# A change to a kernel

A Trainium2 kernel in Tile. Each change is traced through the code before it is run; then its result is given, and at the end why.

## The inputs

From the reference program:

~~~python
D_MODEL = 1024
BATCH = 1
SEQ = 1024
DEPTH = 1
DEC_BATCH = 8
DEC_SEQ = 1
PAST_LEN = 8192
PAGE_SIZE = 128
RMS_EPS = 1e-6
SC_DIM = D_MODEL
SC_WIDTH = 3
SSM_D_INNER = 2 * D_MODEL
SSM_HEAD_DIM = 64
SSM_HEADS = SSM_D_INNER // SSM_HEAD_DIM
SSM_STATE = 128
SSM_GROUPS = 4
SSM_CONV = 4
SSM_CHUNK = 128
SSM_CONV_DIM = SSM_D_INNER + 2 * SSM_GROUPS * SSM_STATE
MEM_LEN = 256
ATTN_HEADS = 4
ATTN_HEAD_DIM = D_MODEL // ATTN_HEADS
ATTN_DIM = ATTN_HEADS * ATTN_HEAD_DIM
N_BRANCHES = 3
FFN_HIDDEN = ((8 * D_MODEL // 3 + 255) // 256) * 256
IN_SIZES = (SC_DIM, SC_DIM, SC_DIM, SSM_D_INNER, SSM_CONV_DIM, SSM_HEADS, ATTN_DIM, N_BRANCHES * D_MODEL)
IN_COLS = sum(IN_SIZES)
kernel_name = 'hybrid_gated_conv_ssd_memattn_step'
~~~

The reference program's inputs, by name, type and shape:

~~~text
x_prompt: float32 [1, 1024, 1024]
x_sample: float32 [8, 1, 1024]
mem_prompt: float32 [1, 256, 1024]
cache_mem_k: float32 [1, 8, 256, 4, 256]
cache_mem_v: float32 [1, 8, 256, 4, 256]
state_conv: float32 [1, 8, 2, 1024]
state_ssm_conv: float32 [1, 8, 3, 3072]
state_ssm: float32 [1, 8, 32, 64, 128]
norm_mix_w: float32 [1, 1024]
w_in: float32 [1, 1024, 12320]
sc_conv_w: float32 [1, 3, 1024]
w_sc_out: float32 [1, 1024, 1024]
ssm_conv_w: float32 [1, 4, 3072]
ssm_conv_b: float32 [1, 3072]
ssm_dt_bias: float32 [1, 32]
ssm_a_log: float32 [1, 32]
ssm_d: float32 [1, 32]
ssm_norm_w: float32 [1, 2048]
w_ssm_out: float32 [1, 2048, 1024]
norm_mem_w: float32 [1, 1024]
w_mem_k: float32 [1, 1024, 1024]
w_mem_v: float32 [1, 1024, 1024]
w_attn_o: float32 [1, 1024, 1024]
w_merge_o: float32 [1, 1024, 1024]
norm_ffn_w: float32 [1, 1024]
w_ffn_gate: float32 [1, 1024, 2816]
w_ffn_up: float32 [1, 1024, 2816]
w_ffn_down: float32 [1, 2816, 1024]
norm_final_w: float32 [1024]
~~~

## The kernel

This version passes the check below. Parts that the changes do not touch are left out, as marked.

~~~python
from collections import deque
from contextlib import ExitStack, nullcontext
import concourse.bass as bass
import concourse.tile as tile
from concourse import mybir
from concourse.masks import make_identity
from concourse._compat import with_exitstack
F32 = mybir.dt.float32
F32R = mybir.dt.float32r
AF = mybir.ActivationFunctionType
ALU = mybir.AluOpType
AX = mybir.AxisListType
PSUM = bass.MemoryType.PSUM
DRAM = bass.MemoryType.DRAM
P = 128
D = 1024
T = 1024
NS = 8
TT = T + NS
# ... lines 20 to 23 left out
KD = D // P
# ... lines 25 to 34 left out
C_SCB, C_SCC, C_SCX, C_Z, C_XBC, C_DT, C_Q, C_G = 0, 1024, 2048, 3072, 5120, 8192, 8224, 9248
@with_exitstack
def tile_kernel(ctx: ExitStack, tc, a, o):
    nc = tc.nc
    V, S, G, PE, SY = nc.vector, nc.scalar, nc.gpsimd, nc.tensor, nc.sync
# ... lines 40 to 59 left out
    def flat(ps):
        return ps[:, :, :CW]
    def t3(t, lo=0):
        return t[:, lo : lo + TT].rearrange("p (n c) -> p n c", n=NCH)
# ... lines 64 to 102 left out
    class Step:
        def __init__(self, src, name, run):
            self.src, self.name, self.run = src, name, run
        def __call__(self):
            self.run()
    def run_next(*queues):
        q = [f for d in queues for f in d]
        (queues[0] or queues[-1]).popleft()
        if len(q) > 1 and isinstance(q[1], Step):
# ... lines 112 to 122 left out
    def ev_tile(name, shape=(P, TT + 4), dt=F32):
        return ev.tile(list(shape), dt, tag="ev", name=name)
# ... lines 125 to 130 left out
    pend = deque()
    def tick():
        if pend:
            f = pend.popleft()
            if f is not None:
                f()
    def flush():
        while pend:
            tick()
    pace = [3, 0.0]
    seam, owed = [], []
    def gemm(w, acts, name, width=P, off=0):
        hi, lo = w
        ps = mm_ps(name)
        nk = len(acts)
        n = int(pace[0] + pace[1])
        pace[1] += pace[0] - n
# ... lines 148 to 164 left out
    def wblock(w, col):
        return w[:, col : col + P].rearrange("(k p) c -> p k c", p=P)
# ... lines 167 to 174 left out
    def st_raw(src, name):
        raw = wp.tile([P, 1024], F32, tag="raw", name=name)
        in_turn("raw", SY.dma_start(raw.rearrange("p (k c) -> p k c", k=KD), src))
# ... lines 178 to 227 left out
    def strassen(src1, src2, forms, nm, sums, outs, early=None, after_t3=None, ready=None, hook=None):
# ... lines 229 to 235 left out
        o11, o12, o21, o22 = outs()
# ... lines 237 to 288 left out
    xT_d = dram("xT_d", [KD, P, TT])
# ... lines 290 to 292 left out
    gt_d = dram("gt_d", [24, P, TT])
    mg_d = dram("mg_d", [KD, P, TT])
    yr_d = dram("yr_d", [KD, P, TT])
    yg_d = dram("yg_d", [KD, P, TT])
# ... lines 297 to 299 left out
    x2_d = dram("x2_d", [KD, P, TT])
# ... lines 301 to 313 left out
    w_in = a["w_in"][0]
# ... lines 315 to 320 left out
    xn = [(act_tile("ah", f"xnh{k}"), act_tile("al", f"xnl{k}")) for k in range(KD)]
    xw = [act_tile(("ah", "al")[k % 2], f"xw{k}", F32) for k in range(KD)]
    ps_dt, ps_b0 = mm_ps("ps_dt"), mm_ps("ps_B0")
    with tc.tile_pool(name="p0", bufs=1) as p0:
# ... lines 325 to 355 left out
        ps = sm_ps("ps_prm")
# ... lines 357 to 361 left out
        w_dt = weights(wblock(w_in, C_DT), "wdt")
        w_b0 = weights(wblock(w_in, C_XBC + 16 * P), "wB0")
# ... lines 364 to 401 left out
        def first_products(g3, k):
# ... lines 403 to 405 left out
            for ps, (wh, wl) in ((ps_dt, w_dt), (ps_b0, w_b0)):
                PE.matmul(ps[:, g3, :CW], wh[:, ks], ah[:, cw], start=(k == 0), stop=False)
                PE.matmul(ps[:, g3, :CW], wh[:, ks], al[:, cw], start=False, stop=False)
                PE.matmul(ps[:, g3, :CW], wl[:, ks], ah[:, cw], start=False, stop=(k == KD - 1))
# ... lines 410 to 412 left out
        for g3 in range(3):
            c, n_all = span(g3)
            for k in range(KD):
# ... lines 416 to 425 left out
        for k in range(KD):
# ... lines 427 to 456 left out
    V.tensor_scalar(t3(dtr), flat(ps_dt)[:HEADS], bias, None, op0=ALU.add)
# ... lines 458 to 465 left out
        ps = sm_ps("ps_dtT")
# ... lines 467 to 491 left out
        ps = sm_ps("ps_ac")
# ... lines 493 to 515 left out
            hs = slice(g * HPG, (g + 1) * HPG)
            for d, t in ((ac_d, act_), (ea_d, eat_)):
                SY.dma_start(d[g].rearrange("c h p -> h c p"), t[hs].rearrange("h (c p) -> h c p", p=P))
    def dt_sample():
        esm = pd_.tile([NS, HEADS], F32, tag="esm", name="esm")
        S.activation(esm, da[:NS, 8, :], AF.Exp)
        exp2 = pd_.tile([16, 2], F32, tag="exp2", name="exp2")
        SY.dma_start(exp2, a["ssm_d"].rearrange("l (t two) -> (l t) two", two=2))
        ex = pd_.tile([16, 2, 64], F32, tag="ex", name="ex")
        V.tensor_copy(ex, bc(exp2.unsqueeze(2), [16, 2, 64]))
        ps = sm_ps("ps_ex")
        for i in range(4):
            exs = pd_.tile([NS, 1024], F32, tag="wide", bufs=2, name=f"exs{i}")
            val = dtT[:NS, 8, :] if i < 2 else esm
            hv = val[:, (i % 2) * 16 : (i % 2) * 16 + 16]
            V.tensor_copy(exs.rearrange("b (h r) -> b h r", r=64), bc(hv.unsqueeze(2), [NS, 16, 64]))
            for j in range(8):
                PE.transpose(
                    ps[:, (i * 8 + j) * NS : (i * 8 + j + 1) * NS], exs[:, j * P : (j + 1) * P], ident[:NS, :NS]
                )
        PE.transpose(ps[:, 256:272], ex.rearrange("t a b -> t (a b)"), ident[:16, :16])
        V.tensor_copy(dts.rearrange("p t b -> p (t b)"), ps[:, :128])
        V.tensor_copy(es.rearrange("p t b -> p (t b)"), ps[:, 128:256])
        V.tensor_copy(dpar, ps[:, 256:272])
    def proj(col, name):
        return gemm(weights(wblock(w_in, col), "w" + name), xn, "ps_" + name)
    def conv(acc, u, hist, key, ct, nt, taps, bias):
        w = [par(key, j * nt + ct) for j in range(taps)]
        hv = hist[:, ct, :].rearrange("p (b j) -> p b j", j=taps - 1)
        ap_s = acc[:, T:TT]
        if bias is None:
            S.activation(acc[:, :T], u[:, 0:T], AF.Copy, scale=w[0])
            V.tensor_scalar(ap_s, hv[:, :, 0], w[0], None, op0=ALU.mult)
        else:
            S.activation(acc[:, :T], u[:, 0:T], AF.Identity, scale=w[0], bias=bias)
            V.tensor_scalar(ap_s, hv[:, :, 0], w[0], bias, op0=ALU.mult, op1=ALU.add)
        for j in range(1, taps - 1):
            V.scalar_tensor_tensor(acc[:, :T], u[:, j : j + T], w[j], acc[:, :T], op0=ALU.mult, op1=ALU.add)
            V.scalar_tensor_tensor(ap_s, hv[:, :, j], w[j], ap_s, op0=ALU.mult, op1=ALU.add)
        j = taps - 1
        V.scalar_tensor_tensor(acc[:, :TT], u[:, j : j + TT], w[j], acc[:, :TT], op0=ALU.mult, op1=ALU.add)
    def sc_pairs(ct):
        accs = []
        for i in (ct, ct + 1):
            o = []
            def outs(i=i, o=o):
                o.extend([pa_["u"](f"c{i}"), pa_["u"](f"su{i}")])
                u = o[1][:, 2 : 2 + TT]
                return o[0][:, HS[0]], o[0][:, HS[1]], None, u[:, HS[1]]
            pa = strassen(
                wblock(w_in, C_SCC + i * P), wblock(w_in, C_SCX + i * P), xforms, f"C{i}", pa_["s"], outs
            )
            c, u = o
            G.memset(u[:, 0:2], 0.0)
            ux = u[:, 2 : 2 + TT]
            V.scalar_tensor_tensor(h3(ux[:, HS[0]]), pa, -1.0, h3(c[:, HS[0]]), op0=ALU.mult, op1=ALU.mult)
            V.tensor_mul(ux[:, HS[1]], ux[:, HS[1]], c[:, HS[1]])
            G.tensor_copy(tail_sc[:, 0, :, i], u[:, T : T + 10])
            acc = ev_tile(f"sacc{i}")
            conv(acc, u, h_sc, "scw", i, 8, 3, None)
            accs.append(acc)
        o = []
        pend.extend([steps.popleft() for _ in range(2)])
        def outs():
            o.extend([pa_["u"](f"b{ct}"), pa_["u"](f"b{ct + 1}")])
            return o[0][:, HS[0]], o[0][:, HS[1]], None, o[1][:, HS[1]]
        pa = strassen(
            wblock(w_in, C_SCB + ct * P), wblock(w_in, C_SCB + (ct + 1) * P), xforms, f"B{ct}", pa_["s"], outs
        )
        a1, a2 = (t[:, :TT] for t in accs)
        V.tensor_mul(a1, a1, o[0][:, :TT])
        SY.dma_start(sc_d[ct], a1)
        V.scalar_tensor_tensor(h3(a2[:, HS[0]]), pa, -1.0, h3(a2[:, HS[0]]), op0=ALU.mult, op1=ALU.mult)
        V.tensor_mul(a2[:, HS[1]], a2[:, HS[1]], o[1][:, HS[1]])
        SY.dma_start(sc_d[ct + 1], a2)
    def q_step(i):
        def s():
            ps = proj(C_Q + i * P, f"q{i}")
            t = ev_tile(f"q{i}")
            S.copy(t3(t), flat(ps))
# ... lines 596 to 608 stand in the diff
        acc = ev_tile("a" + name)
        conv(acc, u, h_xc, "xcw", ct, 24, 4, par("scb", ct))
        S.activation(acc[:, :TT], acc[:, :TT], AF.Silu)
        if ct < 16:
            G.tensor_tensor(dts[:, ct, :], acc[:, T:TT], dts[:, ct, :], op=ALU.mult)
        else:
            G.tensor_copy(bcs[:, ct % 4, :, ct // 20], acc[:, T:TT])
        S.dma_start(xs_d[ct], acc[:, :TT])
    def xbc_tile(ct, name, ps=None, w=None):
        if ps is None:
            ps = gemm(w, xn, "ps_" + name)
        u = ev_tile("u" + name)
        S.copy(t3(u, 3), flat(ps))
        xbc_conv(ct, u, name)
    def xbc_pair(c1, c2, after_t3=None):
        us = []
        def outs():
            us.extend([pa_["u"](f"u{c1}"), pa_["u"](f"u{c2}")])
            return us[0][:, 3 : 3 + HT], us[0][:, 3 + HT : 3 + TT], None, us[1][:, 3 + HT : 3 + TT]
        pa = strassen(
            wblock(w_in, C_XBC + c1 * P), wblock(w_in, C_XBC + c2 * P), xforms, f"X{c1}", pa_["s"], outs,
            after_t3=after_t3,
        )
        xbc_conv(c1, us[0], f"x{c1}")
        S.activation(h3(us[1][:, 3 : 3 + HT]), pa, AF.Copy, scale=-1.0)
        xbc_conv(c2, us[1], f"x{c2}")
    def z_step(i):
        ps = proj(C_Z + i * P, f"z{i}")
        t = ev_tile(f"z{i}")
        S.activation(t3(t), flat(ps), AF.Silu)
        S.dma_start(zs_d[i], t[:, :TT])
    def plain_pair(col, dst, i, nm, func, hook=None, after_t3=None):
        os = []
        def outs():
            os.extend([pa_["u"](f"{nm}{i}"), pa_["u"](f"{nm}{i + 1}")])
            return os[0][:, HS[0]], os[0][:, HS[1]], None, os[1][:, HS[1]]
        pa = strassen(
            wblock(w_in, col + i * P), wblock(w_in, col + (i + 1) * P), xforms, f"{nm}{i}", pa_["s"], outs,
            hook=hook, after_t3=after_t3,
        )
        S.activation(os[0][:, :TT], os[0][:, :TT], func)
        S.dma_start(dst[i], os[0][:, :TT])
        S.activation(os[1][:, HS[1]], os[1][:, HS[1]], func)
        S.activation(h3(os[1][:, HS[0]]), pa, func, scale=-1.0)
        S.dma_start(dst[i + 1], os[1][:, :TT])
    def z_pair(i, hook=None):
        plain_pair(C_Z, zs_d, i, "Z", AF.Silu, hook)
    def gate_pair(i, after_t3=None):
        plain_pair(C_G, gt_d, i, "G", AF.Sigmoid, None, after_t3)
    ssd = ExitStack()
    pool = {}
    def b3(t, n):
        return t.rearrange("p (a b) -> p a b", a=n)
    def sp_tile(shape, tag, name, bufs=2, at="ssd"):
        return pool[at].tile(shape, F32, tag=tag, bufs=bufs, name=name)
    def bc_rows():
        ps = sm_ps("psbc")
        PE.transpose(ps[: 8 * NS, :P], bcs.rearrange("p g b w -> p (g b w)"), ident)
        t = ev_tile("bcr", (8 * NS, P))
        S.copy(t, ps[: 8 * NS, :P])
        SY.dma_start(bc_d.rearrange("g b w p -> (g b w) p"), t)
    def s_rows(t, g, b):
        h = t[0, b, g * HPG : (g + 1) * HPG]
        return h.rearrange("h p n -> (h p) n").rearrange("(t q) n -> q t n", q=P)
    samp = {}
    def s_load(p):
        g, b = divmod(2 * p, NS)
        if p % 2 == 0:
            samp["r"] = ev_tile(f"sr{p}")
            rows_ = bc_d[g, b : b + 4].rearrange("b w p -> (b w p)")
            SY.dma_start(samp["r"][:, :1024], rows_.unsqueeze(0).to_broadcast([P, 1024]))
        samp[p] = act_tile(("ah", "al")[p % 2], f"st{p}", F32), samp["r"]
        for i in range(2):
            SY.dma_start(b3(samp[p][0][:, 512 * i : 512 * i + 512], 4), s_rows(a["state_ssm"], g, b + i))
    def s_step(n):
        g, b = divmod(n, NS)
        t, r = samp[n // 2]
        st = b3(t[:, 512 * (n % 2) : 512 * (n % 2) + 512], 4)
        rb, rc = (r[:, 256 * (n % 4) + P * w : 256 * (n % 4) + P * w + P] for w in range(2))
        for i in range(4):
# ... lines 689 to 715 left out
    def with_steps(n, pair):
        assert not pend
        pend.extend([steps.popleft() for _ in range(n)])
        pair()
        assert not pend
    def ssd_pieces(g, xg, bcg, hold):
# ... lines 722 to 785 left out
            py = sm_ps("py" + nm)
# ... lines 787 to 796 left out
        def third(c):
# ... lines 798 to 804 left out
            else:
                s_new = state["next"]
                ins = V.tensor_tensor(s_new, pss, s_new, op=ALU.add)
# ... lines 808 to 920 left out
    pend.extend([None, dt_softplus, dt_sums, dt_rows, dt_sample])
# ... lines 922 to 962 left out
    w_c0 = weights(wblock(w_in, C_XBC + 20 * P), "wC0")
# ... lines 964 to 974 left out
    memT = [
        (pm.tile([P, KD, P], F32R, tag=f"mh{m}", name=f"memh{m}"), pm.tile([P, KD, P], F32R, tag=f"ml{m}", name=f"meml{m}"))
        for m in range(2)
    ]
    mem_sb = []
    def mem_load():
        for m in range(2):
            t = ev_tile(f"mem{m}", (P, D))
            SY.dma_start(t, a["mem_prompt"][0, m * P : (m + 1) * P, :])
            mem_sb.append(t)
    def mem_rms():
        for m in range(2):
            junk = memT[m][0].rearrange("p k c -> p (k c)")
            S.activation(junk, mem_sb[m], AF.Square, accum_out=mst[:, m : m + 1])
        rsqrt(pm, mrs, mst, D, [P, 2], "m")
        for m in range(2):
            V.tensor_scalar(mem_sb[m], mem_sb[m], mrs[:, m : m + 1], None, op0=ALU.mult)
    def mem_t(m, half):
        hi, lo = memT[m]
        ps = sm_ps(f"ps_mt{m}{half}")
        for k4 in range(4):
            k = half * 4 + k4
            PE.transpose(ps[:, k4 * P : (k4 + 1) * P], mem_sb[m][:, k * P : (k + 1) * P], ident)
        for k4 in range(4):
            k = half * 4 + k4
            pk = ps[:, k4 * P : (k4 + 1) * P]
            S.activation(hi[:, k, :], pk, AF.Copy, scale=par("mem", k))
            V.scalar_tensor_tensor(
                lo[:, k, :], pk, par("mem", k), f32(hi)[:, k, :], op0=ALU.mult, op1=ALU.subtract
            )
    pss_kv = []
    def kv_block(j, q):
        wname, oname, scr = (("w_mem_k", "mk", k_d), ("w_mem_v", "mv", v_d))[j // 4]
        c = slice((j % 4) * 256, (j % 4 + 1) * 256)
        if q == 0:
            pss_kv[:] = [sm_ps(f"ps_kv{j}{m}") for m in range(2)]
        wh, wl = weights(
            a[wname][0, q * 512 : (q + 1) * 512, c].rearrange("(k p) c -> p k c", p=P), f"wkv{j}{q}"
        )
        for k4 in range(4):
            k = q * 4 + k4
            ks = slice(k4 * 256, (k4 + 1) * 256)
            for m, (mh, ml) in enumerate(memT):
                pm_ = pss_kv[m][:, :256]
                PE.matmul(pm_, mh[:, k, :], wh[:, ks], start=(k == 0), stop=False)
                PE.matmul(pm_, ml[:, k, :], wh[:, ks], start=False, stop=False)
                PE.matmul(pm_, mh[:, k, :], wl[:, ks], start=False, stop=(k == KD - 1))
        if q == 0:
            return
        t = ev_tile(f"kv{j}", (P, 2, 256))
        for m in range(2):
            S.copy(t[:, m, :], pss_kv[m][:, :256])
        S.dma_start(o[oname][0, 0].rearrange("(m p) h d -> p m (h d)", p=P)[:, :, c], t)
        S.dma_start(scr[:, :, c].rearrange("m p c -> p m c"), t)
    mem_load()
    pend.extend([None, mem_rms, None])
    pend.extend(lambda m=m: [mem_t(m, half) for half in range(2)] for m in range(2))
    pend.extend(lambda j=j, q=q: kv_block(j, q) for j in range(8) for q in range(2))
    z_step(1)
    def plain3():
        for kt in range(4):
            split_to(*xforms["T3"][kt], raw3[kt // 2][:, HS[kt % 2]])
    mm_stack.close()
    mm_stack = ExitStack()
    st_stack = ExitStack()
    pst[0] = st_stack.enter_context(tc.tile_pool(name="pst1", bufs=1, space=PSUM))
    for i in (2, 4, 6, 8, 10, 12):
        z_pair(i, plain3 if i == 2 else None)
    flush()
    mem_stack.close()
    pxa = pa_stack.enter_context(tc.tile_pool(name="pxa", bufs=1, side="right"))
    pa_["u"] = lambda nm: pxa.tile([P, TT + 4], F32, tag="u", bufs=3, name=nm)
    pa_["s"] = lambda nm: pxa.tile([P, 1024], F32, tag="s", name=nm) if nm[-1] == "a" else ev_tile(nm, (P, 1024))
    for i in (17, 18, 19):
        xbc_pair(i, i + 4)
    bc_rows()
    s_slots()
    for i in range(4):
        xbc_pair(4 * i, 4 * i + 1)
        with_steps(3 if i else 0, lambda: gate_pair(4 * i))
        xbc_pair(4 * i + 2, 4 * i + 3)
        with_steps(3, lambda: gate_pair(4 * i + 2))
        sc_pairs(2 * i)
# ... lines 1058 to 1063 stand in the diff
    pend.append(lambda: b12s.extend(again(rb)))
    groups = [([], [], {}) for _ in range(GROUPS)]
    def load_group(g):
        xg, bcg, _ = groups[g]
        for i, part in ((16, "ah"), (20, "al")):
            t = act_tile(part, f"bc{i}{g}", F32)
            SY.dma_start(t, xs_d[i + g])
            bcg.append(t)
        for i in range(4):
            t = act_tile(("ah", "al")[i % 2], f"x{g}{i}", F32)
            SY.dma_start(t, xs_d[g * 4 + i])
            xg.append(t)
    def plain():
        loaded["wq0"] = load_raw(wblock(w_in, C_Q), "wq0")
# ... lines 1078 to 1084 stand in the diff
    pmm[0] = mm_stack.enter_context(tc.tile_pool(name="pmm1", bufs=2, space=PSUM))
    for name in ("ssr", "ssd", "ssy"):
        pool[name] = ssd.enter_context(tc.tile_pool(name=name, bufs=2, side="right"))
# ... lines 1088 to 1095 stand in the diff
        t = ev_tile(f"in0{k}")
        SY.dma_start(t[:, :TT], src[k])
        ahead.append(t)
    def out_in(src):
        acts[:] = split
        split.clear()
        for k in range(len(acts), KD):
            if not ahead:
                out_load(src, k)
            acts.append(split_act(ahead.popleft()[:, :TT], f"b0{k}"))
    def out_ahead(src):
        for k in range(2):
            out_load(src, k)
        def between(k):
            if k > 1:
                split.append(split_act(ahead.popleft()[:, :TT], f"b0{k - 2}"))
                out_load(src, k)
        seam.append(between)
    def out_part(i, m, w, src, nxt):
        nm = f"{i}{m}"
        if m == 0:
            out_in(src)
        if i != 1:
            gt = ev_tile(f"gt{nm}")
            SY.dma_start(gt[:, :TT], gt_d[(0, 8, 8)[i] + m])
        if i == 2:
            t = ev_tile(f"yr{nm}")
            SY.dma_start(t[:, :TT], yr_d[m])
        if m == KD - 1:
            out_ahead(nxt)
        ps = gemm(weights(wblock(w, m * P), f"wo{nm}"), acts, f"po{nm}")
        if i == 0:
            V.tensor_mul(t3(gt), flat(ps), t3(gt))
            owed.append(lambda: SY.dma_start(mg_d[m], gt[:, :TT]))
        elif i == 1:
            t = ev_tile(f"yr{nm}")
            S.copy(t3(t), flat(ps))
            S.dma_start(yr_d[m], t[:, :TT])
        else:
            V.tensor_tensor(t3(t), flat(ps), t3(t), op=ALU.add)
            V.tensor_mul(t[:, :TT], t[:, :TT], gt[:, :TT])
            owed.append(lambda: SY.dma_start(yg_d[m], t[:, :TT]))
    split = []
    outs = deque()
    ins = ((sc_d, a["w_sc_out"][0]), (yb_d, a["w_ssm_out"][0, 0:D]), (yb_d[8:16], a["w_ssm_out"][0, D : 2 * D]), (at_d, None))
    for i, (src, w) in enumerate(ins[:3]):
        outs.extend(
            Step(
                wblock(w, m * P), f"wo{i}{m}",
                lambda i=i, m=m, w=w, src=src, nxt=ins[i + 1][0]: out_part(i, m, w, src, nxt),
            )
            for m in range(KD)
        )
    for g in range(GROUPS):
        xg, bcg, hold = groups[g]
        pieces = ssd_pieces(g, xg, bcg, hold)
        if g > 0:
            pend.extend([lambda g=g: load_group(g), None])
        pend.extend(pieces[:-3])
# ... lines 1155 to 1161 stand in the diff
        run_next(fillers, outs)
    assert not fillers
    q_rows()
    flush()
    ssd.close()
    ph1.close()
    def conv_state(tl, q, w, op_, os_, pads):
        n = w * 8
        t = ev_tile(f"cs{w}_{q}", (n, P))
        ps = sm_ps(f"pcs{w}_{q}")
        PE.transpose(ps[:n, :P], tl[:, q].rearrange("p j i -> p (j i)"), ident)
        S.copy(t, ps[:n, :P])
        c = slice(q * 8 * P, (q + 1) * 8 * P)
        S.dma_start(op_[:, c].rearrange("j (i c) -> j i c", c=P), t[: pads * 8, :])
        S.dma_start(os_[:, c].rearrange("b (i c) -> b i c", c=P), t[pads * 8 :, :])
    states = [lambda: conv_state(tail_sc, 0, 10, o["p_conv"][0, 0], o["s_conv"][0, :, 1, :], 2)]
    for q in range(3):
        states.append(lambda q=q: conv_state(tail_xc, q, 11, o["p_xconv"][0, 0], o["s_xconv"][0, :, 2, :], 3))
    att_stack = ExitStack()
    at = att_stack.enter_context(tc.tile_pool(name="att", bufs=2))
    if True:
        kTh = at.tile([P, KD, MEM], F32R, tag="kTh", bufs=1, name="kTh")
        kTl = at.tile([P, KD, MEM], F32R, tag="kTl", bufs=1, name="kTl")
        vh = at.tile([P, 2, D], F32R, tag="vh", bufs=1, name="vh")
        vl = at.tile([P, 2, D], F32R, tag="vl", bufs=1, name="vl")
        o_s = at.tile([P, 8, NS], F32, tag="o_s", bufs=1, name="o_s")
        sc_s = at.tile([P, 2, NS, AH], F32, tag="sc_s", bufs=1, name="sc_s")
        pTs = at.tile([P, 2, NS * AH], F32, tag="pTs", bufs=1, name="pTs")
        def kv_in(m):
            vv = ev_tile(f"vv{m}", (P, D))
            SY.dma_start(vv, v_d[m])
            S.copy(vh[:, m, :], vv)
            V.tensor_sub(vl[:, m, :], vv, f32(vh)[:, m, :])
            kk = ev_tile(f"kk{m}", (P, D))
            SY.dma_start(kk, k_d[m])
            for half in range(2):
                ps = sm_ps(f"pskT{m}{half}")
                for i in range(4):
                    k = half * 4 + i
                    PE.transpose(ps[:, i * P : (i + 1) * P], kk[:, k * P : (k + 1) * P], ident)
                kh = kTh[:, half * 4 : half * 4 + 4, m * P : (m + 1) * P]
                S.copy(kh, b3(ps, 4))
                V.tensor_sub(kTl[:, half * 4 : half * 4 + 4, m * P : (m + 1) * P], b3(ps, 4), kh.bitcast(F32))
        qbs = {}
        kcs = {}
        def s_query(b):
            qbs[b] = at.tile([P, D], F32, tag="qb", bufs=1, name=f"qb{b}")
            SY.dma_start(qbs[b], qs_d[b : b + 1, :].to_broadcast([P, D]))
        def s_keys(b, m):
            kcs[b, m] = at.tile([P, D], F32, tag="kc", name=f"kc{b}{m}")
            SY.dma_start(kcs[b, m], a["cache_mem_k"][0, b, m * P : (m + 1) * P].rearrange("m h d -> m (h d)"))
        def s_scores(b, m):
            kc = kcs.pop((b, m))
            for h in range(AH):
                c = slice(h * 256, (h + 1) * 256)
                with tc.issue_after(slot[0]):
                    V.scalar_tensor_tensor(
                        kc[:, c], kc[:, c], 1.0, qbs[b][:, c], op0=ALU.mult, op1=ALU.mult,
                        accum_out=sc_s[:, m, b, h : h + 1],
                    )
        def softmax(pr, src, n, npart, name):
            mxs = at.tile([P, 4], F32, tag="mx", name="mx" + name)
            mx, sm = mxs[:, :2], mxs[:, 2:]
            sv = b3(src, n)
            V.tensor_reduce(mx[:npart, :n], sv, axis=AX.X, op=ALU.max)
            ins = V.tensor_scalar(mx[:npart, :n], mx[:npart, :n], -1.0 / 16.0, None, op0=ALU.mult)
            for i in range(n):
                S.activation(
                    pr[:, i, :], sv[:, i, :], AF.Exp, scale=1.0 / 16.0, bias=mx[:npart, i : i + 1],
                    accum_out=sm[:npart, i : i + 1],
                )
            V.reciprocal(sm[:npart, :n], sm[:npart, :n])
            for i in range(n):
                V.tensor_scalar(pr[:, i, :], pr[:, i, :], sm[:npart, i : i + 1], None, op0=ALU.mult)
            return ins.ins
        s_hold = {}
        def s_softmax():
            ps = sm_ps("pss_sc")
            for m in range(2):
                PE.transpose(
# ... lines 1242 to 1276 left out
            for i in range(8):
                PE.transpose(ps[:, i * NS : (i + 1) * NS], t[:, i * P : (i + 1) * P], ident[:NS, :NS])
            V.tensor_copy(o_s.rearrange("p t b -> p (t b)"), ps[:, :64])
            SY.dma_start(at_d[:, :, T:TT].rearrange("t p b -> p t b"), o_s)
        heads = {}
        slot = [None]
        def a_load(h):
            qt = []
            for i in range(2):
                t = ev_tile(f"qT{h}{i}")
                SY.dma_start(t[:, :TT], q_d[2 * h + i])
                qt.append(split_act(t[:, :TT], f"q{h}{i}"))
            heads[h] = [qt, [], {}]
        def a_scores(h, l2):
            qt = heads[h][0]
            nm = f"{h}_{l2}"
            ps = sm_ps("psa" + nm)
            for i in range(2):
                ls = slice((l2 * 2 + i) * P, (l2 * 2 + i + 1) * P)
                po = ps[:, i * MEM : (i + 1) * MEM]
                for dk in range(2):
                    qh, ql = qt[dk]
                    kh, kl = kTh[:, 2 * h + dk, :], kTl[:, 2 * h + dk, :]
                    PE.matmul(po, qh[:, ls], kh, start=(dk == 0), stop=False)
                    PE.matmul(po, qh[:, ls], kl, start=False, stop=False)
                    PE.matmul(po, ql[:, ls], kh, start=False, stop=(dk == 1))
            pr = at.tile([P, 2, MEM], F32, tag="pr", bufs=3, name="pr" + nm)
            heads[h][2][l2] = pr
            slot[0] = softmax(pr, ps, 2, P, nm)
        def a_probs(h, l2):
            if l2 == 0:
                heads[h][1] = [(act_tile("ah", f"pTh{h}{m}"), act_tile("al", f"pTl{h}{m}")) for m in range(2)]
            pr = heads[h][2].pop(l2)
            ps = sm_ps(f"psp{h}_{l2}")
            for m in range(2):
                for i in range(2):
                    PE.transpose(
                        ps[:, (m * 2 + i) * P : (m * 2 + i + 1) * P], pr[:, i, m * P : (m + 1) * P], ident
                    )
            c = slice(l2 * 256, (l2 + 1) * 256)
            for m in range(2):
                ph, pl = heads[h][1][m]
                pv = ps[:, m * 256 : (m + 1) * 256]
                S.copy(ph[:, c], pv)
                V.tensor_sub(pl[:, c], pv, f32(ph)[:, c])
        def a_out(h, dk):
            ot = ev_tile(f"ot{h}{dk}")
            ds = slice(h * 256 + dk * P, h * 256 + (dk + 1) * P)
            for n in range(2):
                c = slice(n * 512, (n + 1) * 512)
                ps = sm_ps(f"psv{h}{dk}{n}")
                for m in range(2):
                    ph, pl = heads[h][1][m]
                    PE.matmul(ps, vh[:, m, ds], ph[:, c], start=(m == 0), stop=False)
                    PE.matmul(ps, vh[:, m, ds], pl[:, c], start=False, stop=False)
                    PE.matmul(ps, vl[:, m, ds], ph[:, c], start=False, stop=(m == 1))
                S.copy(ot[:, c], ps)
            S.dma_start(at_d[2 * h + dk, :, :T], ot[:, :T])
        pieces = [[(kv_in, 0)], [(kv_in, 1), (a_load, 0)], [], []]
        for h in range(AH):
            for l2 in range(LAG + 4):
                late = [(a_probs, h, l2 - LAG)] if l2 >= LAG else []
                pieces.append(late + ([(a_scores, h, l2)] if l2 < 4 else []))
            if h + 1 < AH:
                pieces.append([(a_load, h + 1)])
            pieces.append([(a_out, h, 0)])
            pieces.append([(a_out, h, 1)])
        for b in range(NS):
            at_ = 3 + 5 * b
            for i, fs in enumerate(
                ([(s_query, b), (s_keys, b, 0)], [(s_keys, b, 1)], [], [(s_scores, b, 0)], [(s_scores, b, 1)])
            ):
                pieces[at_ + i].extend(fs)
        def run(fs):
            for f, *args in fs:
                f(*args)
        pieces = [lambda fs=fs: run(fs) for fs in pieces]
        pieces += [s_softmax, lambda: s_values(0), s_probs, None]
        for b in range(NS):
            pieces += [lambda b=b: s_out(b), None]
# ... lines 1357 to 1366 stand in the diff
        outs.append(Step(wblock(a["w_attn_o"][0], 0), "wo30", None))
        while len(outs) > 1:
            run_next(outs)
    def big(name):
        return ph2.tile([P, TT], F32, tag="big", bufs=8, name=name)
    merged = []
    out_in(at_d)
    for m in range(KD):
        w = weights(wblock(a["w_attn_o"][0], m * P), f"wo3{m}")
        if m + 1 < KD:
            loaded[f"wo3{m + 1}"] = load_raw(wblock(a["w_attn_o"][0], (m + 1) * P), f"wo3{m + 1}")
        merged.append(big(f"mg{m}"))
        SY.dma_start(merged[m], mg_d[m])
        yg = ev_tile(f"yg{m}")
        SY.dma_start(yg[:, :TT], yg_d[m])
        gt = ev_tile(f"gt3{m}")
        SY.dma_start(gt[:, :TT], gt_d[16 + m])
        ps = gemm(w, acts, f"po3{m}")
        V.tensor_add(merged[m], merged[m], yg[:, :TT])
        V.tensor_mul(t3(gt), flat(ps), t3(gt))
        V.tensor_add(merged[m], merged[m], gt[:, :TT])
    aux_stack = ExitStack()
    auxp = aux_stack.enter_context(tc.tile_pool(name="aux", bufs=3))
    def aux(name):
        return auxp.tile([P, TT], F32, tag="aux", name=name)
    mg = [split_act(merged[m], f"mgs{m}") for m in range(KD)]
    x2 = [None] * KD
    rfs = [None, None]
    def norm_half(half, sq):
        rfs[half] = ev_tile(f"rf{half}")
        t = rfs[half]
        starts = [n * HC + c for n in range(2) for c in (0, P, HC - P)]
        ps = sm_ps(f"psf{half}")
        for i, c in enumerate(starts):
            PE.matmul(ps[:, i : i + 1], sq[:, c : c + P], ones[:, 0:1], start=True, stop=True)
        r, v = t[:, 600:606], t[:, 606:612]
        s_ = t[:, 612:618]
        V.tensor_scalar(v, ps[:, :6], 1.0 / D, EPS, op0=ALU.mult, op1=ALU.add)
        S.activation(s_, v, AF.Sqrt)
        V.reciprocal(r, s_)
        V.tensor_mul(s_, r, r)
        V.scalar_tensor_tensor(s_, v, -0.5, s_, op0=ALU.mult, op1=ALU.mult)
        V.scalar_tensor_tensor(r, s_, 1.5, r, op0=ALU.add, op1=ALU.mult)
        for n in range(2):
            ps = sm_ps(f"psr{half}{n}")
            for i in range(3):
                c = starts[i]
                PE.transpose(ps[:, c : c + P], bc(r[:, 3 * n + i : 3 * n + i + 1], [P, P]), ident)
            S.copy(t[:, n * HC : (n + 1) * HC], ps[:, :HC])
    def normed(m, half):
        t = x2[m][:, HS[half]]
        V.scalar_tensor_tensor(t, t, par("ffn", m), rfs[half][:, :HT], op0=ALU.mult, op1=ALU.mult)
        return t
    forms = {}
    fx = {}
    def form(f, kt, src):
        if kt % 2 == 0:
            mk = fx.get(f) or (lambda part, nm: act_tile(part, nm, shape=(P, 2, HT)))
            pair = (mk("ah", f"{f}{kt}h"), mk("al", f"{f}{kt}l"))
            forms.setdefault(f, []).extend(tuple(t[:, i, :] for t in pair) for i in range(2))
        split_to(*forms[f][kt], src)
    def form_first(kt):
        form("B11", kt, normed(kt, 0))
    def form_second(kt):
        form("B21", kt, normed(kt + 4, 0))
    for half in range(2):
        sq = ev_tile(f"sq{half}")
        for m in range(KD):
            xt = aux(f"xT{half}{m}")
            SY.dma_start(xt[:, :HT], xT_d[m][:, HS[half]])
            wh, wl = weights(wblock(a["w_merge_o"][0], m * P), f"wm{half}{m}")
            ps = mm_ps(f"pm{half}{m}")
            for k, (ah, al) in enumerate(mg):
                if k in (0, 3, 6):
                    tick()
                ks = slice(k * P, (k + 1) * P)
                for i, (wt, x) in enumerate(((wh, ah), (wh, al), (wl, ah))):
                    for n in range(2):
                        PE.matmul(
                            ps[:, n, :HC], wt[:, ks], x[:, half * HT + n * HC : half * HT + (n + 1) * HC],
                            start=(k == 0 and i == 0), stop=(k == KD - 1 and i == 2),
# ... lines 1448 to 1458 left out
        if half == 0:
            pend.extend([None, None] + [lambda sq=sq: norm_half(0, sq)] + [None])
            for kt in range(4):
                pend.extend([lambda kt=kt: form_first(kt), None, lambda kt=kt: form_second(kt), None])
# ... lines 1463 to 1474 left out
    for i, (nm, j) in enumerate((("g", 0), ("u", 0), ("g", 2), ("u", 2), ("g", 4), ("u", 4))):
# ... lines 1476 to 1481 left out
        blocks.append(
            (wblock(ffn[nm], j * P), f"{nm}{j}", lambda nm=nm, j=j: ev_tile(f"{nm}{j}e")[:, :TT], keep)
# ... lines 1484 to 1490 left out
    g0 = st_sums(wblock(ffn["g"], 0), wblock(ffn["g"], P), "g0", ev_sums)
# ... lines 1492 to 1506 left out
    def hidden_pair(nm, j):
        o = []
        e = early.get((nm, j))
        def outs():
# ... lines 1511 to 1519 left out
        pa = strassen(
            wblock(src, j * P), wblock(src, (j + 1) * P), forms, f"{nm}{j}",
            ev_sums, outs, e, ready=g0 if (nm, j) == ("g", 0) else None,
# ... lines 1523 to 1553 left out
    def down(js, hs):
        nk = len(js)
        for m in range(KD):
# ... lines 1557 to 1568 left out
            V.tensor_tensor(t3(x2[m]), flat(ps), t3(x2[m]), op=ALU.add)
    hs[0], hs[1], hs[2] = hidden(0), hidden(1), hidden(2)
    for m in range(KD):
# ... lines 1572 to 1611 left out
    ):
        w = c1 - c0
        for m0 in range(0, KD, 3):
            ms = range(m0, min(m0 + 3, KD))
# ... lines 1616 to 1627 left out
_INS = [
    "x_prompt", "x_sample", "mem_prompt", "cache_mem_k", "cache_mem_v", "state_conv", "state_ssm_conv", "state_ssm",
    "norm_mix_w", "w_in", "sc_conv_w", "w_sc_out", "ssm_conv_w", "ssm_conv_b", "ssm_dt_bias", "ssm_a_log", "ssm_d",
# ... lines 1631 to 1638 left out
def kernel(**inputs):
# ... lines 1640 to 1645 left out
    arrays, ins, outs = {}, {}, {}
    for name in _INS:
        x = _np.ascontiguousarray(inputs[name])
        arrays[f"in_{name}_dram"] = x
        ins[name] = nc.dram_tensor(f"in_{name}_dram", x.shape, _mybir.dt.from_np(x.dtype), kind="ExternalInput").ap()
    for name, shape in _OUTS:
        outs[name] = nc.dram_tensor(f"out_{name}_dram", shape, F32, kind="ExternalOutput").ap()
    with _tile.TileContext(nc) as tc:
        tile_kernel(tc, ins, outs)
    r = _run(nc, [arrays], core_ids=[0])
    return tuple(r.results[0][f"out_{name}_dram"] for name, _ in _OUTS)
~~~

## The check

Each version is built for the chip and then run in the instruction-level simulator with its race detector on. The run must end, and the outputs must be finite and agree with the reference within bounds. A version can fail by a data race, a semaphore race, a deadlock, NaN or inf, wrong values, a read of memory that it has not written, or a refusal by the build. The simulator fills memory that was never written with NaN and refuses most reads of bytes that still belong to an earlier tile. Tile gives a tile its slot at its first write; tiles of one tag take their slots in the order in which the code first writes them, while other ready work may be reordered; a deadlock over slots is found when the kernel is built.

## Change 1, to the kernel above

~~~diff
--- before.py
+++ after.py
@@ -596,13 +596,6 @@
             G.tensor_copy(qs[:, i, :], t[:, T:TT])
             S.dma_start(q_d[i], t[:, :TT])
         return [Step(wblock(w_in, C_Q + i * P), f"wq{i}", s)]
-    def gate_step(i):
-        def s():
-            ps = proj(C_G + i * P, f"g{i}")
-            t = ev_tile(f"g{i}")
-            S.activation(t3(t), flat(ps), AF.Sigmoid)
-            S.dma_start(gt_d[i], t[:, :TT])
-        return [Step(wblock(w_in, C_G + i * P), f"wg{i}", s)]
     def xbc_conv(ct, u, name):
         G.memset(u[:, 0:3], 0.0)
         G.tensor_copy(tail_xc[:, ct // 8, :, ct % 8], u[:, T : T + 11])
@@ -1058,6 +1051,8 @@
     with_steps(3, lambda: z_pair(14))
     with_steps(2, lambda: gate_pair(16))
     assert not steps
+    gate_pair(18)
+    gate_pair(20)
     rb = ev_tile("rb")
     SY.dma_start(rb[:, :TT], r_d.to_broadcast([P, TT]))
     b12s = []
@@ -1078,7 +1073,7 @@
         load_group(0)
         for kt in range(4):
             split_to(*xforms["T3"][kt], b12s[kt // 2][:, HS[kt % 2]])
-    gate_pair(18, plain)
+    gate_pair(22, plain)
     st_stack.close()
     pa_stack.close()
     ch_stack.close()
@@ -1088,8 +1083,6 @@
     fillers = deque()
     for i in range(8):
         fillers.extend(q_step(i))
-    for i in range(20, 24):
-        fillers.extend(gate_step(i))
     acts = []
     ahead = deque()
     def out_load(src, k):
@@ -1155,7 +1148,7 @@
         pend.append(lambda g=g, hold=hold: [z_load(g, t, hold) for t in range(2)])
         pend.extend(pieces[-3:])
         pend.extend(z_pieces(g, xg, hold) + [None] + group_norm(g, xg, hold))
-    pace[0] = len(pend) / (len(fillers) + KD)
+    pace[:] = len(pend) / (len(fillers) + KD + 2) + 1e-6, 0.0
     while fillers or pend:
         if len(fillers) == 1:
             out_ahead(sc_d)
@@ -1357,10 +1350,10 @@
         pend.extend(pieces)
         pend.extend(states)
         pend.extend([None, s_back])
-        pace[0] = 5
+        pace[:] = len(pend) / (len(outs) - 1) + 1e-6, 0.0
         while pend:
             run_next(outs)
-        pace[0] = 3
+        pace[:] = 3, 0.0
         att_stack.close()
         ph2 = ctx.enter_context(tc.tile_pool(name="ph2", bufs=1))
         assert not pend
~~~

### Trace

1. The hunks, in order.
 - Hunk 1 removes `gate_step`, which had one `gemm`, one `ev` tile and one write of `gt_d[i]` per gate tile.
 - Hunk 2 adds `gate_pair(18)` and `gate_pair(20)` before `rb`. They touch pool tag "u", the "s" sums, `xforms`, the `pst1` PSUM and `gt_d[18..21]`.
 - Hunk 3 makes the pair that carries `plain` number 22, writing `gt_d[22]` and `gt_d[23]`.
 - Hunk 4 drops four fillers, leaving eight `q_step`s.
 - Hunk 5 sets `pace` to `len(pend) / (len(fillers) + KD + 2) + 1e-6` and clears its carry.
 - Hunk 6 sets `pace` for attention from `len(pend) / (len(outs) - 1)`, then resets it to 3 with no carry.

2. Hunk 1: does any name still need `gate_step`? The only printed call is the loop `for i in range(20, 24)`, which hunk 4 removes. No printed wait belonged to it, since Tile places the semaphores. Closed.

3. Columns and indices of the new pairs. Pair 22 reads blocks `C_G + 22 * P` and `C_G + 23 * P`. The last starts at 9248 + 2944 = 12192 and ends at 12320. `IN_COLS` is 3072 + 2048 + 3072 + 32 + 1024 + 3072 = 12320, so it fits exactly. `gt_d` has 24 planes, and 16 to 23 are now written by pairs 16, 18, 20 and 22, each once. The readers are `gt_d[(0, 8, 8)[i] + m]`, planes 0 to 15, and `gt_d[16 + m]` near the end, so every plane read has an earlier writer.

4. Are the Strassen operands intact in pairs 18 and 20? `plain` destroys one: `split_to(*xforms["T3"][kt], b12s[kt // 2][:, HS[kt % 2]])` overwrites the T3 form with the plain quadrant that `xn` needs. It is called only through `after_t3`, now of pair 22. Pairs 18 and 20 pass no `after_t3` and precede it, so all three pairs see the true T3. `z_pair(2, plain3)` used another hook much earlier, and pairs 0 to 16 already ran after it with the same forms. After pair 22 the only users of `xn` are the eight `q_step`s, which need the plain form and get it. Gates 20 to 23 no longer need it. Closed by the position of `plain`.

5. `b12s` must hold its tiles when `plain` indexes them. `pend.append(lambda: b12s.extend(again(rb)))` stands after pairs 18 and 20 and before pair 22. Only pair 22 can tick it, just as only pair 18 could before. Had the append come before the added pairs, `again` would have been ticked in pair 18, but it is not. The inside of `strassen` is left out, yet the call that ticks and then calls `plain` has the same form.

6. Do the added pairs run properly with `pend` empty? `with_steps` ends in `assert not pend`, and `tick` begins with `if pend:`. A pair with nothing queued already occurs: `with_steps(3 if i else 0, ...)` with i = 0 runs `gate_pair(0)` that way. The "u" ring has 3 slots and each pair writes two, while earlier pairs' tiles end their lives at `S.dma_start(dst[i + 1], ...)`, which is earlier in code. So a "u" tile can wait only on instructions already written. The PSUM pool is still open, because `st_stack.close()` follows pair 22. `pa_stack` likewise closes afterwards.

7. `plain` loads `loaded["wq0"]`, and the first filler is named `wq0`. That order is unchanged. In the loop `run_next` forms `q = [f for d in queues for f in d]`, so after `wq7` comes `outs[0]`, named `wo00`. The prefetch lines are left out, but they take whatever `q[1]` is, and `outs` holds Steps. `out_ahead(sc_d)` fires when one filler remains, now `wq7`. Its seam splits `b0{k-2}` inside that gemm, the last use of `xn`, as gate 23 was before. The old slots are released by matmuls of that same gemm.

8. Hunk 5 by hand. There are 8 fillers, so the divisor is 18: q 0 to 7, `out_part(0, 0..7)`, then `out_part(1, 0)` and `out_part(1, 1)`. With L pieces the first trip takes int(L/18). The carry keeps the fractions, and trip 18 brings the sum to L + 0.000018, hence L. The 1e-6 outweighs rounding. The tuple assignment to `pace[:]` keeps two entries. The tick positions in `gemm` are left out, so whether n about a ninth larger than before is always delivered cannot be counted. If some were not, the loop would merely take more `outs`.

9. The new overlap: part 1 now begins while `pend` still holds SSD work. Does it read `yb_d` before that is written? `out_ahead(yb_d)` runs in `out_part(0, 7)`, trip 16, when 15/18 of L, about 83 percent, has been ticked. It and `between` read planes 0 to 7 through `out_load(src, k)`. Pieces are queued group by group, each ending in `group_norm(g, xg, hold)`. The norm's body is left out, but the group's channel tiles are `g * 4 + i`, so planes 0 to 7 would come from groups 0 and 1, done at about half of L. Planes 8 to 15 are first loaded in `out_part(1, 7)`, six trips after trip 18, with `pend` long drained and `flush()` passed. Closed, given that numbering.

10. Can the slots lock in that overlap? At the seam in trip 16, each new `b0` pair follows the matmuls that release the old pair. `ahead` keeps about two `ev` tiles, beside one `gt`. The same seam stood in trip 12 of 20 for `sc_d` and trip 20 for `yb_d`, also among SSD pieces, and it now meets them at trips 8 and 16. The `ev` and `act` buffer counts, and the tiles that `z_load` and the norm hold, are left out, so this stays a possible deadlock rather than a found one. `out_part(1, 0)` splits the last two `ahead` tiles into `b06` and `b07` before its gemm, and adds one short-lived `yr` tile after it.

11. Hunk 6 by hand. With 10 of 24 outs used, 14 remain and the divisor is 13. The largest index written is 3 + 35 + 4 = 42, so at least 43 pieces exist. LAG of 3 gives 4 + 4 × 9 + 3 = 43. Adding 4, 16, 4 states and 2 makes 69. 69/13 is 5.3077: trip 1 ticks 5, trip 4 ticks 6 (the sum reaches 21.23), and trip 13 reaches 69.000013, that is 69.

12. The danger here is the last Step, `out_part(2, 7)`, which calls `out_ahead(at_d)`. `at_d[:, :, T:TT]` is written by one of the last pieces, so reading it with `pend` non-empty would take unwritten columns. The while loop drains within the 13 Steps that precede it, then `assert not pend`, and only then does the appended `wo30` let that Step run. A leftover would need gemm to drop ticks at n = 6. The old loop's `pace` was fractional too, so fractions are no new kind of value. The `- 1` in the divisor is what keeps this Step out.

13. After that, `pace[:] = 3, 0.0` gives integer ticks again, and the carry cannot leak into later gemms. DRAM `yr_d[m]` is written in part 1 and read in part 2, in code order, which Tile orders.

14. No certain fault was found. The riskiest new access is the load of `yb_d` in trip 16 while SSD pieces remain, closed by the group-by-group queue and the six further trips before planes 8 to 15. Next come the `at_d` read, closed by the `len(outs) - 1` divisor, and unseen slot counts, where a deadlock would be the first failure. The forecast is that the version passes.

Verdict before the run: it passes the check (chance of passing: 79 in 100).

### Result

The version passed the check. It also gave the right result on a Trainium2 chip.

## Why change 1 passed

A near version produced NaN or inf:

~~~text
NonfiniteError: at_d_90 has 1024 nan elements, 0.7751937984496124%
~~~

From that version to this one:

~~~diff
--- before.py
+++ after.py
@@ -1149,5 +1149,5 @@
         pend.extend(pieces[-3:])
         pend.extend(z_pieces(g, xg, hold) + [None] + group_norm(g, xg, hold))
-    pace[0] = len(pend) / (len(fillers) + KD + 2)
+    pace[:] = len(pend) / (len(fillers) + KD + 2) + 1e-6, 0.0
     while fillers or pend:
         if len(fillers) == 1:
@@ -1351,8 +1351,8 @@
         pend.extend(states)
         pend.extend([None, s_back])
-        pace[0] = 5
+        pace[:] = len(pend) / (len(outs) - 1) + 1e-6, 0.0
         while pend:
             run_next(outs)
-        pace[0] = 3
+        pace[:] = 3, 0.0
         att_stack.close()
         ph2 = ctx.enter_context(tc.tile_pool(name="ph2", bufs=1))
~~~

The change moves two more `out_part`s into the SSD loop, so attention starts with 14 Steps left where it had 16. The last of them, `out_part(2, 7)`, calls `out_ahead(nxt)` on `at_d`, while the sample columns `at_d[:, :, T:TT]` are written late in `pend` (likely by `s_back`, whose header is left out). All pieces must therefore be ticked in the 13 Steps before it. `pace[:] = len(pend) / (len(outs) - 1) + 1e-6, 0.0` sizes the rate to exactly that, and the cleared carry and the 1e-6 guard the rounding.

The near version kept `pace[0] = 5`. The largest index in `pieces[at_ + i]` forces at least 43 entries, hence at least 69 pieces in `pend`. Thirteen Steps at 5 tick 65, so `while pend` runs `out_part(2, 7)` too, and its load comes before the store in code. The message fits: 1024 NaN at 0.775 percent means 132096 elements, one plane of 128 × 1032, with 128 × 8 unwritten. Before the change 16 Steps remained, and with 69 pieces 14 sufficed. The rule comes from code and message: Tile orders a DRAM load only after stores already written in the code.

The trace in hindsight. Step 12 decided it: it named the `at_d` read by the last Step and the `- 1` that keeps this Step out, which is the near version's failure. Step 14 ranked the `yb_d` load first and this second; the near run shows that the second is the one that broke. The counts hold on recounting: 10 of 24 outs used, 14 left, 43 and 69 pieces, 5.3077 a trip. `LAG` is not printed, but index 42 forces it to at least 3, so 69 is a minimum. Step 12's remark that the old loop's pace was fractional fits only the SSD loop; the attention loop's old pace was 5. Steps 8 to 10 and 12 rested on left-out tick positions, the norm's body and buffer counts; the pass settles the doubts of the slot deadlock and of leftover ticks for this version.

To carry over. When a change moves Steps from one paced loop to an earlier one, recount the later loop's Steps against its queued pieces, and check that the Step which prefetches the next input runs only after the piece that writes that input.
